# Two-layer transformer trunk with attention, a spectral convolution layer and feed-forwards

A Trainium2 kernel in Tile, and a series of changes to it. Each change is traced through the code, then its result is given.

The kernel streams weight blocks from HBM by `wload`, splits those of the projections and feed-forwards into a high and a low float32r part, and builds their products from three TensorE matmuls that accumulate in PSUM banks. Generators issue the main work block by block, and after each `yield` other than `"down"` the function `drive` steps background queues that issue ada sums, filter generation and evacuations by credit rates. ScalarE and VectorE evacuate the banks, normalise, gate and apply activations, while the large activations and their split parts live in 24 slots of tag `q4`. PSUM tiles come from rings over eight one-slot bank tags. Tracked dependencies between instructions, and the release of each tile after its last access, order the engines.

## The inputs

The reference program's inputs, by name, type and shape:

~~~text
x: float32 [1, 256, 2048]
c: float32 [1, 2048]
ctx: float32 [1, 256, 2048]
c_ctx: float32 [2048]
ada_w: float32 [2, 2048, 12288]
ada_b: float32 [2, 12288]
norm1_g: float32 [2, 2048]
norm2_g: float32 [2, 2048]
attn_w_in: float32 [1, 2048, 4608]
attn_w_out: float32 [1, 2048, 2048]
a_q_g: float32 [1, 64]
a_k_g: float32 [1, 64]
a_lam_q1: float32 [1, 64]
a_lam_k1: float32 [1, 64]
a_lam_q2: float32 [1, 64]
a_lam_k2: float32 [1, 64]
a_sub_g: float32 [1, 128]
b_q_g: float32 [1, 128]
b_k_g: float32 [1, 128]
b_sink: float32 [1, 8]
hy_w_in: float32 [1, 2048, 6144]
hy_b_in: float32 [1, 6144]
hy_sconv_w: float32 [1, 3, 6144]
hy_sconv_b: float32 [1, 6144]
hy_f_w0: float32 [1, 33, 64]
hy_f_b0: float32 [1, 64]
hy_f_w1: float32 [1, 64, 64]
hy_f_b1: float32 [1, 64]
hy_f_w2: float32 [1, 64, 64]
hy_f_b2: float32 [1, 64]
hy_f_freq: float32 [1, 64]
hy_f_w3: float32 [1, 64, 8192]
hy_d: float32 [1, 2, 2048]
hy_w_out: float32 [1, 2048, 2048]
ffn_w_gate: float32 [2, 2048, 5632]
ffn_w_val: float32 [2, 2048, 5632]
ffn_conv_w: float32 [2, 3, 5632]
ffn_conv_b: float32 [2, 5632]
ffn_w_down: float32 [2, 5632, 2048]
~~~

## The kernel

This version passes the check below. Parts that the changes do not touch are left out, as marked.

~~~python
import math
from collections import deque
from contextlib import ExitStack, nullcontext
import numpy as np
import concourse.bass as bass
import concourse.tile as tile
from concourse import mybir
from concourse.masks import make_identity
from concourse._compat import with_exitstack
F32 = mybir.dt.float32
F32R = mybir.dt.float32r
I32 = mybir.dt.int32
AF = mybir.ActivationFunctionType
ALU = mybir.AluOpType
AX = mybir.AxisListType
P = 128
D = 2048
T = 256
KT = D // P
NF = 5632
NFT = NF // P
NCH = NF // 512
GRID_W = 64
EPS = 1e-6
NEG = -1e30
QC = 2048
HEMB = 33
HW = 64
COLS = {}
def _col_layout():
    off = 0
    for name, n in (
        ("s", 2 * KT), ("ada_b", 2 * 96), ("n1", 2 * KT), ("n2", 2 * KT), ("hb", 48), ("hsw", 3 * 48),
        ("hsb", 48), ("hd", 2 * KT), ("cw", 2 * 3 * NFT), ("cb", 2 * NFT), ("subg", 1),
        ("fb", 3), ("freq", 1),
    ):
        COLS[name] = (off, n)
        off += n
    return off
NCOLS = _col_layout()
ROWS = {}
def _row_layout():
    off = 0
    for name, n in (("ga", 2 * 64), ("gb", 2 * 128), ("lam", 4 * 64), ("sink", 8)):
        ROWS[name] = (off, n)
        off += n
    return off
NROWS = _row_layout()
ADA_LATER = [(0, 2), (0, 3), (0, 4), (0, 5)] + [(1, j) for j in range(6)]
def _cols(v):
    v = np.asarray(v)
    return v.reshape(v.shape[:-1] + (-1, P)).transpose((v.ndim,) + tuple(range(v.ndim))).reshape(P, -1)
def _twice(v):
    return np.concatenate([v, v], axis=0)
def host_layout(i):
    a = {k: np.asarray(v) for k, v in i.items()}
    def tr(x):
        return np.ascontiguousarray(x[0].T.reshape(KT, P, T).transpose(1, 0, 2))
# ... lines 59 to 67 left out
    def blocks(w):
        w = w.reshape(w.shape[:-2] + (w.shape[-2] // 256, 2, P, w.shape[-1] // 512, 512))
        n = w.ndim - 5
        return w.transpose(tuple(range(n)) + (n, n + 3, n + 2, n + 1, n + 4))
# ... lines 72 to 88 left out
def constants():
    f32 = np.float32
    L = T
    def rope(dim):
        rows = L // GRID_W
        row = np.repeat(np.arange(rows, dtype=f32), GRID_W)
        col = np.tile(np.arange(GRID_W, dtype=f32), rows)
        n_f = dim // 4
        inv = (f32(10000.0) ** (-np.arange(n_f, dtype=f32) / f32(n_f))).astype(f32)
        ang = np.stack([row[:, None] * inv, col[:, None] * inv], axis=1).astype(np.float64)
        c, s = np.cos(ang), np.sin(ang)
        cc = np.stack([c, c], axis=2).reshape(L, dim)
        ss = np.stack([s, -s], axis=2).reshape(L, dim)
        return [v.reshape(2, P, dim).transpose(1, 0, 2).reshape(P, 2 * dim) for v in (cc, ss)]
# ... lines 103 to 132 left out
TAB = {"ca": 0, "sa": 128, "cb": 256, "sb": 512, "mask": 768}
MAGIC = 12582912.0
C1 = 6.28125
_r2 = 2.0 * math.pi - C1
C2 = float(np.float32(np.round(_r2 * 2.0**21) / 2.0**21))
C3 = float(np.float32(2.0 * math.pi - C1 - C2))
PI_F = 3.1415925
START_RATE = 2.0, 1.4
Q_RATE = 5.0
O_RATE = 4.0
KV_ADA, Q_ADA, O_ADA, HY_ADA, HO_ADA = 1.9, 0.7, 0.8, 0.45, 0.6
F0_ADA, F1_ADA = (0.7, 0.6), (0.4, 0.2)
EV_RATE, FLY, LAG = 1.0, 6, 4
DCS = (0, 1), (2,), (3,)
GAP = 3, 5
FILL1, FILL2 = 2.0, 0.8
F_RATE, HY_RATE, HO_RATE = 0.3, 1.2, 2.0
@with_exitstack
def trunk_kernel(ctx, tc, out, xT, cT, cols, rows, f_w0, f_w12, f_w3, ada_w, ada_t, w_in, w_out, hw_in, hw_out,
                 wg, wv, wd, k_tab, k_fg, k_z, k_decay):
    nc = tc.nc
    V, A, PE, SP, G = nc.vector, nc.scalar, nc.tensor, nc.sync, nc.gpsimd
    NQ4, NS2, NRAW, NW, NAR = 24, 7, 6, 3, 6
    pool = ctx.enter_context(tc.tile_pool(name="pool", bufs=1))
    psum = ctx.enter_context(tc.tile_pool(name="psum", bufs=1, space=bass.MemoryType.PSUM))
    dram = ctx.enter_context(tc.tile_pool(name="dram", bufs=1, space=bass.MemoryType.DRAM))
    uid = [0]
    def nm(s):
        uid[0] += 1
        return f"{s}{uid[0]}"
    def q4(shape, dt=F32, name="q"):
        return pool.tile(shape, dt, tag="q4", bufs=NQ4, name=nm(name))
    def s2(shape, dt=F32, name="s"):
        return pool.tile(shape, dt, tag="s2", bufs=NS2, name=nm(name))
    def s1(shape, dt=F32, name="u"):
        return pool.tile(shape, dt, tag="s1", bufs=6, name=nm(name))
    def er(name):
        return pool.tile([P, 512], F32, tag="er", bufs=4, name=nm(name))
    def tiny(shape, name="t"):
        return pool.tile(shape, F32, tag="tiny", bufs=40, name=nm(name))
    def small(n):
        return pool.tile([P, n], F32, tag="small", bufs=4, name=nm("m")) if n > 8 else tiny([P, n])
    lab = ["x"]
    class Ring:
        def __init__(self, *banks):
            self.banks = banks
            self.i = 0
        def __call__(self):
            b = self.banks[self.i % len(self.banks)]
            self.i += 1
            return psum.tile([P, 512], F32, tag=f"bank{b}", bufs=1, name=nm(f"ps{b}_{lab[0]}_"))
        def four(self):
            return [self() for _ in range(4)]
    LO4, HI4 = Ring(0, 1, 2, 3), Ring(4, 5, 6, 7)
    def keep(shape, name, dt=F32):
        return pool.tile(shape, dt, tag=name, name=nm(name))
# ... lines 189 to 197 left out
    def col(name, i=0, n=1):
        o, _ = COLS[name]
        return cst[:, o + i: o + i + n]
    def row(name, i=0, n=None):
        o, m = ROWS[name]
        return rw[:, o + i: o + i + (m if n is None else n)]
    V.memset(ones, 1.0)
    make_identity(nc, ident)
    class Bg:
        def __init__(self):
            self.q = deque()
            self.credit = 0.0
        def add(self, gen, name=None):
            self.q.append((gen, name))
        def step(self, rate):
            self.credit += rate
            while self.credit >= 1.0 and self.q:
                self.credit -= 1.0
                self.one()
            if not self.q:
                self.credit = 0.0
        def one(self):
            keep_ = lab[0]
            lab[0] = self.q[0][1] or "bg"
            try:
                next(self.q[0][0])
            except StopIteration:
                self.q.popleft()
            lab[0] = keep_
        def drain(self, name=None):
            while self.q and (name is None or any(n == name for _, n in self.q)):
                self.one()
    bg, ev_bg = Bg(), Bg()
    def need(*what):
        for lj in what:
            ada_bg.drain(lj)
    calm = [False]
    fill_bg, fill_rate = Bg(), [0.0]
    def drive(gen, rate, ada_rate=0.0):
        up = isinstance(ada_rate, tuple)
        for now in gen:
            if now == "down":
                up = False
                continue
            ada_bg.step(0.0 if calm[0] else ada_rate if not isinstance(ada_rate, tuple) else ada_rate[0] if up else ada_rate[1])
            ev_bg.step(EV_RATE)
            fill_bg.step(fill_rate[0])
            bg.step(rate)
    def wload(src, tag="raw"):
        raw = pool.tile([P, 2, 512], F32, tag=tag, bufs={"raw": NRAW, "araw": NAR}.get(tag, NW), name=nm(f"raw_{lab[0]}_"))
        SP.dma_start(raw, src)
        return raw
    def wsplit(raw):
        hi = pool.tile([P, 2, 512], F32R, tag="whi", bufs=NW, name=nm(f"whi_{lab[0]}_"))
        lo = pool.tile([P, 2, 512], F32R, tag="wlo", bufs=NW, name=nm(f"wlo_{lab[0]}_"))
        A.copy(hi, raw)
        V.tensor_tensor(lo, raw, hi, op=ALU.subtract)
        return hi, lo
    def products(terms):
        terms = list(terms)
        for p in range(3):
            for o, lh, ll, rh, rl, first, last in terms:
                PE.matmul(o, ll if p == 2 else lh, rl if p == 1 else rh, start=first and p == 0, stop=last and p == 2,
                          skip_group_check=True)
    def mm3(o, lh, ll, rh, rl, first, last, **kw):
        PE.matmul(o, lh, rh, start=first, stop=False, **kw)
        PE.matmul(o, lh, rl, start=False, stop=False, **kw)
        PE.matmul(o, ll, rh, start=False, stop=last, **kw)
    def turn(bank):
        for i in range(4):
            with tc.issue_after(last(PE)):
                PE.transpose(bank[:, i * P:(i + 1) * P], ident, ident)
    def split(hi, lo, src):
        A.copy(hi, src)
        V.tensor_tensor(lo, src, hi, op=ALU.subtract)
    def newton(y, v, n):
        t = small(n)
        V.tensor_scalar(t.bitcast(I32), v.bitcast(I32), 1, None, op0=ALU.logical_shift_right)
        V.tensor_scalar(y.bitcast(I32), t.bitcast(I32), -1, 0x5F1FFFF9, op0=ALU.mult, op1=ALU.add)
        V.tensor_tensor(t, y, y, op=ALU.mult)
        V.scalar_tensor_tensor(out=t, in0=t, scalar=-0.703952253, in1=v, op0=ALU.mult, op1=ALU.mult)
        V.scalar_tensor_tensor(out=y, in0=t, scalar=0.703952253 * 2.38924456, in1=y, op0=ALU.add, op1=ALU.mult)
        V.tensor_tensor(t, y, y, op=ALU.mult)
        V.tensor_tensor(t, t, v, op=ALU.mult)
        V.scalar_tensor_tensor(out=t, in0=t, scalar=-10.0 / 3.0, in1=t, op0=ALU.add, op1=ALU.mult)
        V.tensor_scalar(t, t, 0.375, 1.875, op0=ALU.mult, op1=ALU.add)
        V.tensor_tensor(y, y, t, op=ALU.mult)
    def rstd_of(accs, ps):
        pss = ps()
        n = len(accs)
        for tt in range(2):
            for i, a in enumerate(accs):
                PE.matmul(pss[:, tt: tt + 1], a[:, tt * P:(tt + 1) * P], ones[:, 0:1], start=i == 0, stop=i == n - 1)
        v = tiny([P, 2])
        V.tensor_scalar(v, pss[:, 0:2], 1.0 / D, EPS, op0=ALU.mult, op1=ALU.add)
        y = tiny([P, 2])
        newton(y, v, 2)
        pb = ps()
        dg = s2([P, T])
        for tt in range(2):
            V.tensor_scalar(dg[:, tt * P:(tt + 1) * P], ident, y[:, tt: tt + 1], None, op0=ALU.mult)
            PE.matmul(pb[:, tt * P:(tt + 1) * P], ones, dg[:, tt * P:(tt + 1) * P], start=True, stop=True)
        return pb[:, 0:T]
    def square_into(acc, x, first):
        if first:
            A.activation(acc, x, AF.Square)
        else:
            sq = s2([P, T])
            A.activation(sq, x, AF.Square)
            V.tensor_tensor(acc, acc, sq, op=ALU.add)
    class Normed:
        def __init__(self, xg, pb, gain, sh):
            self.a = (xg, pb, gain, sh)
            self.done = {}
        def get(self, g):
            if g not in self.done:
                xg, pb, gain, sh = self.a
                hi = q4([P, 4, T], F32R, "hhi")
                lo = q4([P, 4, T], F32R, "hlo")
                t = q4([P, 4, T], F32, "ht") if pb is not None else xg[g]
                for k in range(4):
                    kt = 4 * g + k
                    if pb is not None:
                        V.tensor_tensor(t[:, k], xg[g][:, k], pb, op=ALU.mult)
                    if g:
                        A.activation(t[:, k], t[:, k], AF.Identity, bias=sh[:, kt:kt + 1], scale=gain[:, kt:kt + 1])
                        A.copy(hi[:, k], t[:, k])
                    else:
                        A.activation(hi[:, k], t[:, k], AF.Identity, bias=sh[:, kt:kt + 1], scale=gain[:, kt:kt + 1])
                        V.tensor_scalar(t[:, k], t[:, k], gain[:, kt:kt + 1], sh[:, kt:kt + 1], op0=ALU.mult, op1=ALU.add)
                    V.tensor_tensor(lo[:, k], t[:, k], hi[:, k], op=ALU.subtract)
                self.done[g] = (hi, lo)
            return self.done[g]
        def all(self):
            return [self.get(g) for g in range(4)]
    sl = pool.tile([P, KT, 32], F32, tag="qs", bufs=2, name="sl")
# ... lines 334 to 341 left out
    V.tensor_copy(slat, sl[:, :, 0])
    def last(eng):
        return next(i for i in reversed(nc.cur_bb.bb.instructions) if i.engine == eng.engine)
    slB = keep([P, D], "slB")
    def spread_s(ps):
        for i in range(4):
            dg = s2([P, 512], F32, "dg")
            for k in range(4):
                A.activation(dg[:, k * P:(k + 1) * P], ident, AF.Copy, scale=slat[:, 4 * i + k:4 * i + k + 1])
            pb = ps()
            PE.matmul(pb, ones, dg, start=True, stop=True)
            A.copy(slB[:, i * 512:(i + 1) * 512], pb)
    class Ada:
        def __init__(self):
            self.todo, self.fly = deque(), deque()
            self.sums, self.done = {}, set()
            self.credit = 0.0
        def add(self, *what):
            for lj in what:
                self.todo.extend((lj, kt, h) for kt in range(KT) for h in range(2))
        def one(self):
            if self.todo:
                lj, kt, h = self.todo.popleft()
                raw = pool.tile([P, 1024], F32, tag="araw", bufs=NAR, name=nm("araw_ada_"))
                SP.dma_start(raw, ada_t[ADA_LATER.index(lj), kt, h])
                self.fly.append((raw, lj, kt, h))
                if len(self.fly) <= LAG:
                    return
            if self.fly:
                raw, lj, kt, h = self.fly.popleft()
                if lj not in self.sums:
                    self.sums[lj] = pool.tile([P, 2, KT], F32, tag="asum", bufs=2, name=nm("asum"))
                acc = self.sums[lj]
                with tc.issue_after(last(V)):
                    V.scalar_tensor_tensor(out=raw, in0=raw, scalar=1.0, in1=slB[:, h * 1024:(h + 1) * 1024],
                                           op0=ALU.mult, op1=ALU.mult, accum_out=acc[:, h, kt:kt + 1])
                if (kt, h) == (KT - 1, 1):
                    l, j = lj
                    V.tensor_tensor(acc[:, 0], acc[:, 0], acc[:, 1], op=ALU.add)
                    V.tensor_tensor(adaV[:, l, j], acc[:, 0], col("ada_b", l * 96 + j * KT, KT), op=ALU.add)
                    self.done.add(lj)
        def step(self, rate):
            self.credit += rate
            while self.credit >= 1.0 and (self.todo or self.fly):
                self.credit -= 1.0
                self.one()
            if not self.todo and not self.fly:
                self.credit = 0.0
        def drain(self, lj):
            while lj not in self.done:
                self.one()
    ada_bg = Ada()
    def gain_of(g, sc, name):
        a = pool.tile([P, KT], F32, tag="gain", bufs=2, name=nm(name))
        V.scalar_tensor_tensor(out=a, in0=sc, scalar=1.0, in1=g, op0=ALU.add, op1=ALU.mult)
        return a
    spec = [[dram.tile([P, 4, 512], F32, name=f"spec{o}{dc}") for dc in range(4)] for o in range(2)]
    def split_const(off, n, name, out=None):
        hi, lo = out or (q4([P, n], F32R, name + x) for x in "hl")
        for h in range(n // 512):
            t = s2([P, 512], F32, "fgt")
            c = slice(512 * h, 512 * h + 512)
            SP.dma_start(t, k_fg[:, off + 512 * h: off + 512 * h + 512])
            split(hi[:, c], lo[:, c], t)
        return hi, lo
    ftag = [LO4]
    layers = []
    def filter_net():
        zt = s2([HEMB, T])
        SP.dma_start(zt, k_z)
        w0 = s1([HEMB, HW])
        SP.dma_start(w0, f_w0)
        w12 = s2([HW, 4 * HW])
        SP.dma_start(w12[:, 0:2 * HW], f_w12)
# ... lines 416 to 418 left out
        for i in range(3):
# ... lines 420 to 429 left out
            V.tensor_scalar(u, u, PI_F, -PI_F, op0=ALU.min, op1=ALU.max)
            a = s2([m, T])
            A.activation(a, u, AF.Sin)
            yield
        V.memset(a[HW:, 0:1], 0.0)
        for src in range(2):
            if src:
                V.tensor_scalar(a[HW:], a[HW:], -1.0, None, op0=ALU.mult)
            hi, lo = (keep([P, T], f"fa{n}{src}", F32R) for n in "hl")
            split(hi, lo, a)
            layers.append((hi, lo))
    def filters(dcs, spare=False):
        if not dcs:
            return
        fhl = q4([P, 1024], F32R, "fm")
        split_const(0, 512, "f", (fhl[:, 0:512], fhl[:, 512:1024]))
        fh, fl = (fhl[:, i * 512:(i + 1) * 512].rearrange("p (t f) -> p t f", t=2) for i in range(2))
        w3v = f_w3.rearrange("w (o d c) -> w o d c", o=2, d=2)
        late = []
        def finish():
            for dst, sums in late:
                V.reciprocal(dst, sums)
            late.clear()
        def samples(o, dc, w3, dec, hl):
            nn = []
            for tt in range(2):
                ab = []
                for i, (sh, sl_) in enumerate(layers):
                    p = ftag[0]()
                    t = slice(tt * P, (tt + 1) * P)
                    mm3(p, sh[:, t], sl_[:, t], w3[0][:, o], w3[1][:, o], True, True)
                    h = s2([P, 512], F32, "hf")
                    V.tensor_tensor(h, p, dec[:, tt], op=ALU.mult)
                    split(hl[2 * i][:, tt], hl[2 * i + 1][:, tt], h)
                    A.activation(h, h, AF.Abs)
                    ab.append(h)
                    finish()
                    yield
                V.tensor_tensor(ab[0], ab[0], ab[1], op=ALU.max)
                nn.append(ab[0])
            V.tensor_tensor(nn[0], nn[0], nn[1], op=ALU.add)
            pn = ftag[0]()
            for c in range(4):
                PE.matmul(pn[:, c:c + 1], nn[0][:, c * P:(c + 1) * P], ones[:, 0:1], start=True, stop=True)
            late.append((invn[:, o, dc * 4:dc * 4 + 4], pn[:, 0:4]))
        def spectra(o, dc, hl):
            for half in range(2):
                so = q4([P, 2, 512], F32, "spo")
                xh, xl = hl[2 * half], hl[2 * half + 1]
                c = slice(half * P, (half + 1) * P)
                pe, po = ftag[0](), ftag[0]()
                mm3(pe, fh[:, 0, c], fl[:, 0, c], xh[:, 0], xl[:, 0], True, True)
                mm3(po, fh[:, 1, c], fl[:, 1, c], xh[:, 1], xl[:, 1], True, True)
                e = s2([P, 512], F32, "se")
                A.activation(e, pe, AF.Copy, scale=1.0 / (2 * T))
                V.scalar_tensor_tensor(out=so[:, 0], in0=po, scalar=1.0 / (2 * T), in1=e, op0=ALU.mult, op1=ALU.add)
                V.scalar_tensor_tensor(out=so[:, 1], in0=po, scalar=(half * 2 - 1) / (2 * T), in1=e, op0=ALU.mult,
                                       op1=ALU.subtract if half else ALU.add)
                yield
                A.dma_start(spec[o][dc][:, 2 * half:2 * half + 2], so)
        before = []
        for dc in dcs:
            if spare:
                w3 = pool.tile([P, 2, 512], F32, tag="araw", bufs=NAR, name=nm("w3"))
                dec = pool.tile([P, 2, 512], F32, tag="araw", bufs=NAR, name=nm("dec"))
            else:
                w3, dec = (q4([P, 2, 512], F32, "w3") for _ in range(2))
            for d in range(2):
                SP.dma_start(w3[d * HW:(d + 1) * HW], w3v[:, :, d, dc * 512:(dc + 1) * 512])
            SP.dma_start(dec, k_decay[:, :, dc * 512:(dc + 1) * 512])
            w3s = [q4([P, 2, 512], F32R, "w3s") for _ in range(2)]
            split(*w3s, w3)
            yield
            for o in range(2):
                hl = [q4([P, 2, 512], F32R, "fhl") for _ in range(4)]
                yield from samples(o, dc, w3s, dec, hl)
                if spare and before:
                    yield from spectra(*before.pop())
                before.append((o, dc, hl))
        if not spare:
            fill_rate[0] = 0.0
        finish()
        for b in before:
            yield from spectra(*b)
    def load_x(src, name):
        g = []
        for i in range(4):
            t = q4([P, 4, T], F32, name)
            SP.dma_start(t, src[:, 4 * i:4 * i + 4])
            g.append(t)
        return g
    def stream_norm(src, res):
        xg = load_x(src, "x0")
        res.extend(xg)
        yield
# ... lines 525 to 540 left out
    LAM_INIT = 0.8 - 0.6 * math.exp(0.0)
    mask = keep([P, 2, P], "mask")
    nlam = keep([P, 1], "lam")
    subg = keep([P, 1], "subg")
    def tA(i, tt):
        return tabA[:, (i * 2 + tt) * 64:(i * 2 + tt) * 64 + 64]
    def tB(i, tt):
        return tabB[:, (i * 2 + tt) * P:(i * 2 + tt) * P + P]
    def attn_tables():
# ... lines 550 to 574 left out
    def group_rstd(srcs, nh, n):
# ... lines 576 to 587 left out
        return [rs[:, b * nh:(b + 1) * nh] for b in range(m)]
    def rope(src, rs, nh, n, gain, cg_, sg_):
        w = nh * n
        xr = er("xr")
# ... lines 592 to 604 left out
    def in_proj(c0, banks, with_ctx):
        for hf in range(8):
            wh, wl = wsplit(wload(w_in[hf, c0 // 512]))
            terms = []
            for k2 in range(2):
                kt = hf * 2 + k2
                for b in range(len(banks)):
                    sh, sl_ = (hN if b < 2 else cN).get(kt // 4)
                    t = slice((b % 2) * P, (b % 2 + 1) * P)
                    terms.append((banks[b], sh[:, kt % 4, t], sl_[:, kt % 4, t], wh[:, k2], wl[:, k2], kt == 0, kt == KT - 1))
            products(terms)
            yield
    KTa = [q4([P, 2, 512], F32, "KTa") for _ in range(4)]
    KTb = q4([P, 2, 512], F32, "KTb")
    Va = [q4([P, 1024], F32, "Va") for _ in range(4)]
    Vb = q4([P, 4, 256], F32, "Vb")
    def transposes(ps, o, n):
        p = ps()
        for i in range(n):
            PE.transpose(p[:, i * P:(i + 1) * P], o[:, i * P:(i + 1) * P], ident)
        return p[:, 0:n * P].rearrange("p (n t) -> p n t", t=P)
    def evac_kv(kind, banks, ring, grp):
# ... lines 627 to 649 left out
    US, UT = Ring(2, 3, 4, 5), Ring(6, 7)
# ... lines 651 to 743 left out
    sel = keep([P, 2], "sel")
    V.tensor_tensor(sel, ident[:, 0:2], ident[:, 32:34], op=ALU.add)
    V.tensor_tensor(sel, sel, ident[:, 64:66], op=ALU.add)
    V.tensor_tensor(sel, sel, ident[:, 96:98], op=ALU.add)
    AD, ST = Ring(4, 5), Ring(0, 1)
    ftag[0] = Ring(6, 7, 2, 3)
    g0, gc0 = (pool.tile([P, KT], F32, tag="gain", bufs=2, name=nm("g")) for _ in range(2))
    def ada_block(g):
        gs = slice(4 * g, 4 * g + 4)
        tags = ("raw", "whi", "raw", "wlo"), ("raw", "araw", "raw", "araw")
        for j in (1, 0):
            lab[0] = f"ada{j}{g}"
            pv = AD()
            for i in range(0, 8, 2):
                raws = [wload(ada_w[i + n, 4 * j + g], tags[g > 0][(i + n) % 4]) for n in range(2)]
                for q in range(4):
                    PE.matmul(pv[32 * q:32 * q + 32], sl[:, 2 * i + q], raws[q // 2][:, q % 2],
                              start=i == 0, stop=i == 6, tile_position=(0, 32 * q))
                yield
            st = s2([P, 512], F32, "adast")
            A.copy(st, pv)
            pt = AD()
            for b in range(4):
                PE.matmul(pt[:, 2 * b:2 * b + 2], st[:, b * P:(b + 1) * P], sel, start=True, stop=True)
            for s, dst in enumerate((adaV[:, 0, j, gs], cada[:, j, gs])):
                V.tensor_tensor(dst, pt[:, 0:8].rearrange("p (b s) -> p b s", s=2)[:, :, s], col("ada_b", j * KT + 4 * g, 4), op=ALU.add)
            if j == 1:
                for a, sc in ((g0, adaV[:, 0, 1, gs]), (gc0, cada[:, 1, gs])):
                    V.scalar_tensor_tensor(out=a[:, gs], in0=sc, scalar=1.0, in1=col("n1", 4 * g, 4), op0=ALU.add, op1=ALU.mult)
    bg.add(filter_net(), "filters")
# ... lines 774 to 837 left out
    QM = Ring(0, 1)
    for c, (kind, c0, grp) in enumerate((("a", 0, 0), ("a", 512, 1), ("b", 1024, 0), ("b", 1536, 1))):
# ... lines 840 to 843 left out
        for b in banks:
            t = pool.tile([P, 512], F32, tag="qs", bufs=2, name=nm("qs"))
# ... lines 846 to 850 left out
    def proj_out(w, passes, xsplit, gate, xs, accs, hook=lambda half, left: None):
        acc = pool.tile([P, T], F32, tag="sqacc", bufs=2, name=nm("sqacc"))
        accs.append(acc)
        def evac(final, half, banks, ct):
            g = half * 8 + ct
            xt = xs[g // 4][:, g % 4]
            V.scalar_tensor_tensor(out=xt, in0=banks[ct // 2][:, (ct % 2) * T:(ct % 2 + 1) * T], scalar=gate[:, g:g + 1], in1=xt, op0=ALU.mult, op1=ALU.add)
            if final and g < 12:
                square_into(acc, xt, g == 0)
            elif final:
                accs.append(s2([P, T], F32, "sq"))
                A.activation(accs[-1], xt, AF.Square)
        def term(banks, ct, wh, wl, k2, xh, xl, k, first, last):
            c = ct % 4
            return (banks[ct // 2][:, (ct % 2) * T:(ct % 2 + 1) * T], wh[:, k2, c * P:(c + 1) * P], wl[:, k2, c * P:(c + 1) * P],
                    xh[:, k], xl[:, k], first, last)
        for p, (order, rings) in enumerate(passes):
            final = p == len(passes) - 1
            n = len(order)
            for half in range(2):
                lab[0] = f"proj{p}{half}"
                banks = rings[half].four()
                if n > 3:
                    turn(banks[0])
                for i, kg in enumerate(order):
                    calm[0] = final and half == 1 and i == n - 1
                    if final:
                        hook(half, n - 1 - i)
                    xh, xl = xsplit(kg)
                    src = lambda sub, j: w[kg * 2 + sub, half * 2 + j]
                    if i < n - 1:
                        for sub in range(2):
                            for j in range(2):
                                wh, wl = wsplit(wload(src(sub, j)))
                                products(term(banks, j * 4 + c, wh, wl, k2, xh, xl, sub * 2 + k2,
                                              i == 0 and sub * 2 + k2 == 0 and c % 2 == 0, False)
                                         for k2 in range(2) for c in range(4))
                                yield
                    else:
                        for j in range(2):
                            ws = [wsplit(wload(src(sub, j))) for sub in range(2)]
                            for c in range(4):
                                ct = j * 4 + c
                                products([term(banks, ct, *ws[k // 2], k % 2, xh, xl, k, n == 1 and k == 0 and ct % 2 == 0, k == 3)
                                          for k in range(4)])
                                if c % 2:
                                    with tc.high_priority() if final else nullcontext():
                                        evac(final, half, banks, ct - 1)
                                        evac(final, half, banks, ct)
                                    yield
    def ffn(l, hN, xs, accs, hook=lambda half, left: None):
        prod = [None] * NCH
        def evac(ch, banks):
            for c in range(4):
                ft = ch * 4 + c
                g, v = banks[c][:, 0:T], banks[c][:, T:2 * T]
                cw = lambda k: col("cw", (l * 3 + k) * NFT + ft)
                t = s2([P, T], F32, "fg")
                A.activation(t, g, AF.Identity, bias=col("cb", l * NFT + ft), scale=cw(1))
                V.scalar_tensor_tensor(out=t[:, 1:], in0=g[:, :T - 1], scalar=cw(0), in1=t[:, 1:], op0=ALU.mult, op1=ALU.add)
                V.scalar_tensor_tensor(out=t[:, :T - 1], in0=g[:, 1:], scalar=cw(2), in1=t[:, :T - 1], op0=ALU.mult, op1=ALU.add)
                A.activation(t, t, AF.Gelu_apprx_tanh)
                V.tensor_tensor(prod[ch][:, c], t, v, op=ALU.mult)
                yield
        for ch in range(NCH):
            lab[0] = f"ffn{l}.{ch}"
            ring = HI4 if ch % 2 == 0 else LO4
            banks = ring.four()
            if ch in (1, 2, 5):
                turn(banks[0])
            for hf in range(8):
                calm[0] = ch == 0 and hf < 2
                hh, hl = hN.get(hf // 2)
                for i, w in enumerate((wg, wv)):
                    wh, wl = wsplit(wload(w[l, hf, ch]))
                    products((banks[c][:, i * T:(i + 1) * T], wh[:, kt % 2, c * P:(c + 1) * P], wl[:, kt % 2, c * P:(c + 1) * P],
                              hh[:, kt % 4], hl[:, kt % 4], kt == 0 and i == 0, kt == KT - 1)
                             for kt in (hf * 2, hf * 2 + 1) for c in range(4))
                    yield
            bg.drain()
            prod[ch] = q4([P, 4, T], F32, "prod")
            bg.add(evac(ch, banks), f"evf{ch}")
        def xsplit(kg):
            if kg == NCH - 1:
                bg.drain()
            hi = q4([P, 4, T], F32R, "ph")
            lo = q4([P, 4, T], F32R, "pl")
            split(hi, lo, prod[kg])
            return hi, lo
        need((l, 5))
        yield "down"
        yield from proj_out(wd[l], [(list(range(NCH)), (LO4, HI4))], xsplit, adaV[:, l, 5], xs, accs, hook)
    OUT_PASSES = [([0, 1, 2], (LO4, LO4)), ([3], (LO4, HI4))]
# ... lines 944 to 947 left out
    osp = {}
    def o_split(kg):
        while kg not in left:
            ev_bg.one()
        while left[kg]:
            bg.one()
        if kg not in osp:
            hi = q4([P, 4, T], F32R, "oh")
            lo = q4([P, 4, T], F32R, "ol")
            split(hi, lo, oT[kg])
            osp[kg] = (hi, lo)
        return osp[kg]
    def fill(dcs, at, rate):
        def hook(*now):
            ftag[0] = HI4 if now[0] == 0 else LO4
            if dcs and now == at:
                fill_bg.add(filters(dcs), "fill")
                fill_bg.one()
                fill_rate[0] = rate
        return hook
    def fill_steps(n):
        for _ in range(n):
            if fill_bg.q:
                with tc.issue_after(wait_for[0]):
                    fill_bg.one()
    wait_for = [None]
    def main_done():
        wait_for[0] = last(PE)
        fill_rate[0] = 0.0
    need((0, 2))
    drive(proj_out(w_out, OUT_PASSES, o_split, adaV[:, 0, 2], xs, accs, fill(DCS[1], (0, 0), FILL1)), O_RATE, O_ADA)
    need((0, 2), (0, 3), (0, 4))
    g2 = gain_of(col("n2", 0, KT), adaV[:, 0, 4], "g2")
    main_done()
    fill_steps(GAP[0])
    with tc.high_priority():
        hN = Normed(xs, rstd_of(accs, LO4), g2, adaV[:, 0, 3])
    fill_steps(GAP[1])
    with tc.high_priority():
        hN.get(0)
    fill_steps(40)
    accs = []
    drive(ffn(0, hN, xs, accs, fill(DCS[2], (1, 4), FILL2)), F_RATE, F0_ADA)
    need((1, 0), (1, 1))
    g1 = gain_of(col("n1", KT, KT), adaV[:, 1, 1], "g1")
    main_done()
    fill_steps(GAP[0])
    with tc.high_priority():
        hN = Normed(xs, rstd_of(accs, LO4), g1, adaV[:, 1, 0])
    fill_steps(GAP[1])
    with tc.high_priority():
        hN.get(0)
    fill_steps(40)
    xsp = dram.tile([P, KT, T], F32, name="xsp")
    for g in range(4):
        SP.dma_start(xsp[:, 4 * g:4 * g + 4], xs[g])
    dih, dil = split_const(512, 1024, "di")
    dh, dl, ih, il = dih[:, 0:512], dil[:, 0:512], dih[:, 512:1024], dil[:, 512:1024]
    zb = keep([P, 48], "zb")
    V.tensor_tensor(zb, col("hb", 0, 48), col("hsw", 48, 48), op=ALU.mult)
    V.tensor_tensor(zb, zb, col("hsb", 0, 48), op=ALU.add)
    zs = {}
    def hy_proj(dc, part):
        lab[0] = f"hy{dc}{part}"
        banks = [LO4() for _ in range(2)]
        c0 = part * D + dc * 512
        for hf in range(8):
            wh, wl = wsplit(wload(hw_in[hf, c0 // 512]))
            hh, hl = hN.get(hf // 2)
            products((banks[c // 2][:, (c % 2) * T:(c % 2 + 1) * T], wh[:, kt % 2, c * P:(c + 1) * P], wl[:, kt % 2, c * P:(c + 1) * P],
                      hh[:, kt % 4], hl[:, kt % 4], kt == 0 and c % 2 == 0, kt == KT - 1)
                     for kt in (hf * 2, hf * 2 + 1) for c in range(4))
            yield
        z = q4([P, 4, T], F32, f"z{part}")
        zs[dc, part] = z
        for c in range(4):
            ct = part * KT + dc * 4 + c
            u = s2([P, T], F32, "hu")
            b = banks[c // 2][:, (c % 2) * T:(c % 2 + 1) * T]
            sw = lambda k: col("hsw", k * 48 + ct)
            A.activation(u, b, AF.Identity, bias=col("hb", ct))
            A.activation(z[:, c], b, AF.Identity, bias=zb[:, ct:ct + 1], scale=sw(1))
            V.scalar_tensor_tensor(out=z[:, c, 1:], in0=u[:, :T - 1], scalar=sw(0), in1=z[:, c, 1:], op0=ALU.mult, op1=ALU.add)
            V.scalar_tensor_tensor(out=z[:, c, :T - 1], in0=u[:, 1:], scalar=sw(2), in1=z[:, c, :T - 1], op0=ALU.mult, op1=ALU.add)
    def hy_conv(dc, o, u, gate):
        sp = [q4([P, 2, 512], F32, "sp") for _ in range(2)]
        for i in range(2):
# ... lines 1035 to 1082 left out
        for st in yt:
            p = HI4()
            for c in range(4):
                PE.transpose(p[:, c * P:(c + 1) * P], st[:, c * P:(c + 1) * P], ident)
            pt.append(p)
        yield
        for c in range(4):
            ct = dc * 4 + c
            t = s2([P, T], F32, "gt")
            A.activation(t, u[:, c], AF.Copy, scale=col("hd", o * KT + ct))
            for p, th in zip(pt, (t[:, 0:P], t[:, T - 1:P - 1:-1])):
                V.scalar_tensor_tensor(out=th, in0=p[:, c * P:(c + 1) * P], scalar=invn[:, o, ct:ct + 1], in1=th, op0=ALU.mult, op1=ALU.add)
            V.tensor_tensor(gate[:, c], t, gate[:, c], op=ALU.mult)
            if c % 2:
                yield
    h2s = {}
    def convs(dc):
        yield from hy_conv(dc, 0, zs[dc, 0], zs[dc, 1])
        yield from hy_conv(dc, 1, zs[dc, 1], zs[dc, 2])
        z = zs.pop((dc, 2))
        hi, lo = q4([P, 4, T], F32R, "h2h"), q4([P, 4, T], F32R, "h2l")
        for k in range(0, 4, 2):
            split(hi[:, k:k + 2], lo[:, k:k + 2], z[:, k:k + 2])
        h2s[dc] = hi, lo
    for dc in range(4):
        for part in range(3):
            drive(hy_proj(dc, part), HY_RATE, HY_ADA)
        bg.drain()
        bg.add(convs(dc), f"conv{dc}")
    def h2split(kg):
        while kg not in h2s:
            bg.one()
        return h2s[kg]
    xs = []
    for g in range(4):
        t = q4([P, 4, T], F32, "xs")
        SP.dma_start(t, xsp[:, 4 * g:4 * g + 4])
        xs.append(t)
    accs = []
    need((1, 2))
    drive(proj_out(hw_out, OUT_PASSES, h2split, adaV[:, 1, 2], xs, accs), HO_RATE, HO_ADA)
    need((1, 3), (1, 4))
    g2 = gain_of(col("n2", KT, KT), adaV[:, 1, 4], "g2b")
    with tc.high_priority():
        hN = Normed(xs, rstd_of(accs, LO4), g2, adaV[:, 1, 3])
        hN.get(0)
# ... lines 1129 to 1131 left out
_INS = ["xT", "cT", "cols", "rows", "f_w0", "f_w12", "f_w3", "ada_w", "ada_t", "w_in", "w_out", "hw_in", "hw_out",
        "wg", "wv", "wd", "k_tab", "k_fg", "k_z", "k_decay"]
def kernel(**inputs):
    import concourse.bacc as _bacc
    from concourse.bass_utils import run_bass_kernel_spmd as _run
    arrays = host_layout(inputs)
    nc = _bacc.Bacc("TRN2", target_bir_lowering=False, num_devices=1, dynamic_dma_scratch_size=1024)
    aps = {n: nc.dram_tensor(n, arrays[n].shape, mybir.dt.from_np(arrays[n].dtype), kind="ExternalInput").ap() for n in _INS}
    o = nc.dram_tensor("out", (P, KT, T), F32, kind="ExternalOutput").ap()
    with tile.TileContext(nc) as tc:
        trunk_kernel(tc, o, **aps)
    r = _run(nc, [{n: arrays[n] for n in _INS}], core_ids=[0])
    y = np.asarray(r.results[0]["out"])
    return np.ascontiguousarray(y.transpose(1, 0, 2).reshape(D, T).T).reshape(1, T, D)
~~~

## The check

Each version is built for the chip and then run in the instruction-level simulator with its race detector on. The run must end, and the outputs must be finite and agree with the reference within bounds. A version can fail by a data race (a PSUM bank conflict among them), a semaphore race, a deadlock, NaN or inf, wrong values, a read of memory that it has not written, or a refusal by the build. The simulator fills memory that was never written with NaN and refuses most reads of bytes that still belong to an earlier tile. Tile gives a tile its slot at its first write; tiles of one tag take their slots in the order in which the code first writes them, while other ready work may be reordered; a deadlock over slots is found when the kernel is built.

## Change 1, to the kernel above

This one passes the check and is taken as given; a later change starts from it.

~~~diff
--- before.py
+++ after.py
@@ -265,8 +265,7 @@
         PE.matmul(o, ll, rh, start=False, stop=last, **kw)
     def turn(bank):
         for i in range(4):
-            with tc.issue_after(last(PE)):
-                PE.transpose(bank[:, i * P:(i + 1) * P], ident, ident)
+            PE.transpose(bank[:, i * P:(i + 1) * P], ident, ident)
     def split(hi, lo, src):
         A.copy(hi, src)
         V.tensor_tensor(lo, src, hi, op=ALU.subtract)
@@ -274,14 +273,17 @@
         t = small(n)
         V.tensor_scalar(t.bitcast(I32), v.bitcast(I32), 1, None, op0=ALU.logical_shift_right)
         V.tensor_scalar(y.bitcast(I32), t.bitcast(I32), -1, 0x5F1FFFF9, op0=ALU.mult, op1=ALU.add)
-        V.tensor_tensor(t, y, y, op=ALU.mult)
-        V.scalar_tensor_tensor(out=t, in0=t, scalar=-0.703952253, in1=v, op0=ALU.mult, op1=ALU.mult)
-        V.scalar_tensor_tensor(out=y, in0=t, scalar=0.703952253 * 2.38924456, in1=y, op0=ALU.add, op1=ALU.mult)
-        V.tensor_tensor(t, y, y, op=ALU.mult)
-        V.tensor_tensor(t, t, v, op=ALU.mult)
-        V.scalar_tensor_tensor(out=t, in0=t, scalar=-10.0 / 3.0, in1=t, op0=ALU.add, op1=ALU.mult)
-        V.tensor_scalar(t, t, 0.375, 1.875, op0=ALU.mult, op1=ALU.add)
-        V.tensor_tensor(y, y, t, op=ALU.mult)
+        G.tensor_tensor(t, y, y, op=ALU.mult)
+        G.tensor_tensor(t, t, v, op=ALU.mult)
+        G.tensor_scalar(t, t, -0.703952253, 0.703952253 * 2.38924456, op0=ALU.mult, op1=ALU.add)
+        G.tensor_tensor(y, y, t, op=ALU.mult)
+        G.tensor_tensor(t, y, y, op=ALU.mult)
+        G.tensor_tensor(t, t, v, op=ALU.mult)
+        u = small(n)
+        G.tensor_scalar(u, t, 0.375, -1.25, op0=ALU.mult, op1=ALU.add)
+        G.tensor_tensor(u, u, t, op=ALU.mult)
+        G.tensor_scalar(u, u, 1.875, None, op0=ALU.add)
+        G.tensor_tensor(y, y, u, op=ALU.mult)
     def rstd_of(accs, ps):
         pss = ps()
         n = len(accs)
@@ -295,7 +297,7 @@
         pb = ps()
         dg = s2([P, T])
         for tt in range(2):
-            V.tensor_scalar(dg[:, tt * P:(tt + 1) * P], ident, y[:, tt: tt + 1], None, op0=ALU.mult)
+            A.activation(dg[:, tt * P:(tt + 1) * P], ident, AF.Copy, scale=y[:, tt: tt + 1])
             PE.matmul(pb[:, tt * P:(tt + 1) * P], ones, dg[:, tt * P:(tt + 1) * P], start=True, stop=True)
         return pb[:, 0:T]
     def square_into(acc, x, first):
~~~

## Change 2, to the kernel above

This one passes the check and is taken as given; a later change starts from it.

~~~diff
--- before.py
+++ after.py
@@ -1014,9 +1014,11 @@
         for hf in range(8):
             wh, wl = wsplit(wload(hw_in[hf, c0 // 512]))
             hh, hl = hN.get(hf // 2)
-            products((banks[c // 2][:, (c % 2) * T:(c % 2 + 1) * T], wh[:, kt % 2, c * P:(c + 1) * P], wl[:, kt % 2, c * P:(c + 1) * P],
-                      hh[:, kt % 4], hl[:, kt % 4], kt == 0 and c % 2 == 0, kt == KT - 1)
-                     for kt in (hf * 2, hf * 2 + 1) for c in range(4))
+            for k2 in range(2):
+                kt = hf * 2 + k2
+                for c in range(4):
+                    mm3(banks[c // 2][:, (c % 2) * T:(c % 2 + 1) * T], wh[:, k2, c * P:(c + 1) * P], wl[:, k2, c * P:(c + 1) * P],
+                        hh[:, kt % 4], hl[:, kt % 4], kt == 0 and c % 2 == 0, kt == KT - 1, skip_group_check=True)
             yield
         z = q4([P, 4, T], F32, f"z{part}")
         zs[dc, part] = z
@@ -1095,23 +1097,23 @@
             V.tensor_tensor(gate[:, c], t, gate[:, c], op=ALU.mult)
             if c % 2:
                 yield
-    h2s = {}
     def convs(dc):
         yield from hy_conv(dc, 0, zs[dc, 0], zs[dc, 1])
         yield from hy_conv(dc, 1, zs[dc, 1], zs[dc, 2])
-        z = zs.pop((dc, 2))
-        hi, lo = q4([P, 4, T], F32R, "h2h"), q4([P, 4, T], F32R, "h2l")
-        for k in range(0, 4, 2):
-            split(hi[:, k:k + 2], lo[:, k:k + 2], z[:, k:k + 2])
-        h2s[dc] = hi, lo
     for dc in range(4):
         for part in range(3):
             drive(hy_proj(dc, part), HY_RATE, HY_ADA)
         bg.drain()
         bg.add(convs(dc), f"conv{dc}")
+    h2s = {}
     def h2split(kg):
-        while kg not in h2s:
-            bg.one()
+        if kg == 3:
+            bg.drain()
+        if kg not in h2s:
+            hi = q4([P, 4, T], F32R, "h2h")
+            lo = q4([P, 4, T], F32R, "h2l")
+            split(hi, lo, zs[kg, 2])
+            h2s[kg] = (hi, lo)
         return h2s[kg]
     xs = []
     for g in range(4):
~~~

## Change 3, on top of change 2

~~~diff
--- before.py
+++ after.py
@@ -1014,11 +1014,9 @@
         for hf in range(8):
             wh, wl = wsplit(wload(hw_in[hf, c0 // 512]))
             hh, hl = hN.get(hf // 2)
-            for k2 in range(2):
-                kt = hf * 2 + k2
-                for c in range(4):
-                    mm3(banks[c // 2][:, (c % 2) * T:(c % 2 + 1) * T], wh[:, k2, c * P:(c + 1) * P], wl[:, k2, c * P:(c + 1) * P],
-                        hh[:, kt % 4], hl[:, kt % 4], kt == 0 and c % 2 == 0, kt == KT - 1, skip_group_check=True)
+            products((banks[c // 2][:, (c % 2) * T:(c % 2 + 1) * T], wh[:, kt % 2, c * P:(c + 1) * P], wl[:, kt % 2, c * P:(c + 1) * P],
+                      hh[:, kt % 4], hl[:, kt % 4], kt == 0 and c % 2 == 0, kt == KT - 1)
+                     for kt in (hf * 2, hf * 2 + 1) for c in range(4))
             yield
         z = q4([P, 4, T], F32, f"z{part}")
         zs[dc, part] = z
~~~

This change replaces the `mm3` loop in `hy_proj` with one `products` call per weight block, issuing all high-by-high matmuls before the two correction passes. Two things are to be checked: whether the `start` matmul of each even `c` clears its bank before any product of either half lands there, and whether `wh` and `wl` stay held until the third pass has read them.

`products` first makes its terms a list, then walks it three times. For `hf == 0` the list holds `kt` 0 with `c` 0 to 3, then `kt` 1. `start=first and p == 0` is true only for `kt` 0 with `c` 0 and 2, one for each of the two banks. Columns 256 to 511 of a bank are first written by the odd `c` that follows, and the second and third walks come later still. Tile serialises the accesses to one bank of a tile, so the scheduler keeps this order. The Trainium skill, "PSUM — Partial Sum Buffer", states that the start clears the bits of the whole bank and that matmuls complete in program order. The odd half's first product overwrites, and each output then gathers 16 x 3 = 48 products.

`wh` is the left operand in walks one and two, and `wl` in walk three, so a block issues 16 matmul reads of `wh` and 8 of `wl`. All 24 are issued before the `yield`, with no background step between them. A tile is released only after its last access. Tags `whi` and `wlo` have three slots each, and no matmul of a block needs a later block's tile, so a fourth `wsplit` waits on work that can run.

Verdict: it passes the check.

Result: the version passed the check.

## Change 4, on top of change 1

This one passes the check and is taken as given; a later change starts from it.

~~~diff
--- before.py
+++ after.py
@@ -137,7 +137,7 @@
 C2 = float(np.float32(np.round(_r2 * 2.0**21) / 2.0**21))
 C3 = float(np.float32(2.0 * math.pi - C1 - C2))
 PI_F = 3.1415925
-START_RATE = 2.0, 1.4
+START_RATE = 2.0, 1.0
 Q_RATE = 5.0
 O_RATE = 4.0
 KV_ADA, Q_ADA, O_ADA, HY_ADA, HO_ADA = 1.9, 0.7, 0.8, 0.45, 0.6
@@ -243,8 +243,8 @@
             ev_bg.step(EV_RATE)
             fill_bg.step(fill_rate[0])
             bg.step(rate)
-    def wload(src, tag="raw"):
-        raw = pool.tile([P, 2, 512], F32, tag=tag, bufs={"raw": NRAW, "araw": NAR}.get(tag, NW), name=nm(f"raw_{lab[0]}_"))
+    def wload(src):
+        raw = pool.tile([P, 2, 512], F32, tag="raw", bufs=NRAW, name=nm(f"raw_{lab[0]}_"))
         SP.dma_start(raw, src)
         return raw
     def wsplit(raw):
@@ -398,8 +398,9 @@
         V.scalar_tensor_tensor(out=a, in0=sc, scalar=1.0, in1=g, op0=ALU.add, op1=ALU.mult)
         return a
     spec = [[dram.tile([P, 4, 512], F32, name=f"spec{o}{dc}") for dc in range(4)] for o in range(2)]
-    def split_const(off, n, name, out=None):
-        hi, lo = out or (q4([P, n], F32R, name + x) for x in "hl")
+    def split_const(off, n, name):
+        hi = q4([P, n], F32R, name + "h")
+        lo = q4([P, n], F32R, name + "l")
         for h in range(n // 512):
             t = s2([P, 512], F32, "fgt")
             c = slice(512 * h, 512 * h + 512)
@@ -443,9 +444,7 @@
     def filters(dcs, spare=False):
         if not dcs:
             return
-        fhl = q4([P, 1024], F32R, "fm")
-        split_const(0, 512, "f", (fhl[:, 0:512], fhl[:, 512:1024]))
-        fh, fl = (fhl[:, i * 512:(i + 1) * 512].rearrange("p (t f) -> p t f", t=2) for i in range(2))
+        fh, fl = (t.rearrange("p (t f) -> p t f", t=2) for t in split_const(0, 512, "f"))
         w3v = f_w3.rearrange("w (o d c) -> w o d c", o=2, d=2)
         late = []
         def finish():
@@ -607,14 +606,12 @@
     def in_proj(c0, banks, with_ctx):
         for hf in range(8):
             wh, wl = wsplit(wload(w_in[hf, c0 // 512]))
-            terms = []
             for k2 in range(2):
                 kt = hf * 2 + k2
                 for b in range(len(banks)):
                     sh, sl_ = (hN if b < 2 else cN).get(kt // 4)
                     t = slice((b % 2) * P, (b % 2 + 1) * P)
-                    terms.append((banks[b], sh[:, kt % 4, t], sl_[:, kt % 4, t], wh[:, k2], wl[:, k2], kt == 0, kt == KT - 1))
-            products(terms)
+                    mm3(banks[b], sh[:, kt % 4, t], sl_[:, kt % 4, t], wh[:, k2], wl[:, k2], kt == 0, kt == KT - 1)
             yield
     KTa = [q4([P, 2, 512], F32, "KTa") for _ in range(4)]
     KTb = q4([P, 2, 512], F32, "KTb")
@@ -752,12 +749,11 @@
     g0, gc0 = (pool.tile([P, KT], F32, tag="gain", bufs=2, name=nm("g")) for _ in range(2))
     def ada_block(g):
         gs = slice(4 * g, 4 * g + 4)
-        tags = ("raw", "whi", "raw", "wlo"), ("raw", "araw", "raw", "araw")
         for j in (1, 0):
             lab[0] = f"ada{j}{g}"
             pv = AD()
             for i in range(0, 8, 2):
-                raws = [wload(ada_w[i + n, 4 * j + g], tags[g > 0][(i + n) % 4]) for n in range(2)]
+                raws = [wload(ada_w[i + n, 4 * j + g]) for n in range(2)]
                 for q in range(4):
                     PE.matmul(pv[32 * q:32 * q + 32], sl[:, 2 * i + q], raws[q // 2][:, q % 2],
                               start=i == 0, stop=i == 6, tile_position=(0, 32 * q))
@@ -918,7 +914,7 @@
             lab[0] = f"ffn{l}.{ch}"
             ring = HI4 if ch % 2 == 0 else LO4
             banks = ring.four()
-            if ch in (1, 2, 5):
+            if ch in (1, 5):
                 turn(banks[0])
             for hf in range(8):
                 calm[0] = ch == 0 and hf < 2
@@ -962,7 +958,7 @@
     def fill(dcs, at, rate):
         def hook(*now):
             ftag[0] = HI4 if now[0] == 0 else LO4
-            if dcs and now == at:
+            if now == at:
                 fill_bg.add(filters(dcs), "fill")
                 fill_bg.one()
                 fill_rate[0] = rate
@@ -1003,8 +999,8 @@
     xsp = dram.tile([P, KT, T], F32, name="xsp")
     for g in range(4):
         SP.dma_start(xsp[:, 4 * g:4 * g + 4], xs[g])
-    dih, dil = split_const(512, 1024, "di")
-    dh, dl, ih, il = dih[:, 0:512], dil[:, 0:512], dih[:, 512:1024], dil[:, 512:1024]
+    dh, dl = split_const(512, 512, "d")
+    ih, il = split_const(1024, 512, "i")
     zb = keep([P, 48], "zb")
     V.tensor_tensor(zb, col("hb", 0, 48), col("hsw", 48, 48), op=ALU.mult)
     V.tensor_tensor(zb, zb, col("hsb", 0, 48), op=ALU.add)
@@ -1097,23 +1093,23 @@
             V.tensor_tensor(gate[:, c], t, gate[:, c], op=ALU.mult)
             if c % 2:
                 yield
-    h2s = {}
     def convs(dc):
         yield from hy_conv(dc, 0, zs[dc, 0], zs[dc, 1])
         yield from hy_conv(dc, 1, zs[dc, 1], zs[dc, 2])
-        z = zs.pop((dc, 2))
-        hi, lo = q4([P, 4, T], F32R, "h2h"), q4([P, 4, T], F32R, "h2l")
-        for k in range(0, 4, 2):
-            split(hi[:, k:k + 2], lo[:, k:k + 2], z[:, k:k + 2])
-        h2s[dc] = hi, lo
     for dc in range(4):
         for part in range(3):
             drive(hy_proj(dc, part), HY_RATE, HY_ADA)
         bg.drain()
         bg.add(convs(dc), f"conv{dc}")
+    h2s = {}
     def h2split(kg):
-        while kg not in h2s:
-            bg.one()
+        if kg == 3:
+            bg.drain()
+        if kg not in h2s:
+            hi = q4([P, 4, T], F32R, "h2h")
+            lo = q4([P, 4, T], F32R, "h2l")
+            split(hi, lo, zs[kg, 2])
+            h2s[kg] = (hi, lo)
         return h2s[kg]
     xs = []
     for g in range(4):
~~~

## Change 5, to the kernel above

~~~diff
--- before.py
+++ after.py
@@ -145,7 +145,7 @@
 EV_RATE, FLY, LAG = 1.0, 6, 4
 DCS = (0, 1), (2,), (3,)
 GAP = 3, 5
-FILL1, FILL2 = 2.0, 0.8
+FILL1, FILL2 = 1.0, 0.8
 F_RATE, HY_RATE, HO_RATE = 0.3, 1.2, 2.0
 @with_exitstack
 def trunk_kernel(ctx, tc, out, xT, cT, cols, rows, f_w0, f_w12, f_w3, ada_w, ada_t, w_in, w_out, hw_in, hw_out,
@@ -438,7 +438,7 @@
             hi, lo = (keep([P, T], f"fa{n}{src}", F32R) for n in "hl")
             split(hi, lo, a)
             layers.append((hi, lo))
-    def filters(dcs, spare=False):
+    def filters(dcs, spare=False, flow=False):
         if not dcs:
             return
         fhl = q4([P, 1024], F32R, "fm")
@@ -503,14 +503,17 @@
             for o in range(2):
                 hl = [q4([P, 2, 512], F32R, "fhl") for _ in range(4)]
                 yield from samples(o, dc, w3s, dec, hl)
-                if spare and before:
+                if (spare or flow) and before:
                     yield from spectra(*before.pop())
                 before.append((o, dc, hl))
-        if not spare:
+        if not spare and not flow:
             fill_rate[0] = 0.0
         finish()
         for b in before:
             yield from spectra(*b)
+        if flow:
+            fill_rate[0] = 0.0
+            turn(ftag[0]())
     def load_x(src, name):
         g = []
         for i in range(4):
@@ -957,11 +960,16 @@
             split(hi, lo, oT[kg])
             osp[kg] = (hi, lo)
         return osp[kg]
-    def fill(dcs, at, rate):
+    def both(*hooks):
+        def hook(*now):
+            for h in hooks:
+                h(*now)
+        return hook
+    def fill(dcs, at, rate, flow=False):
         def hook(*now):
             ftag[0] = HI4 if now[0] == 0 else LO4
             if dcs and now == at:
-                fill_bg.add(filters(dcs), "fill")
+                fill_bg.add(filters(dcs, flow=flow), "fill")
                 fill_bg.one()
                 fill_rate[0] = rate
         return hook
@@ -975,19 +983,14 @@
         wait_for[0] = last(PE)
         fill_rate[0] = 0.0
     need((0, 2))
-    drive(proj_out(w_out, OUT_PASSES, o_split, adaV[:, 0, 2], xs, accs, fill(DCS[1], (0, 0), FILL1)), O_RATE, O_ADA)
+    drive(proj_out(w_out, OUT_PASSES, o_split, adaV[:, 0, 2], xs, accs), O_RATE, O_ADA)
     need((0, 2), (0, 3), (0, 4))
     g2 = gain_of(col("n2", 0, KT), adaV[:, 0, 4], "g2")
-    main_done()
-    fill_steps(GAP[0])
     with tc.high_priority():
         hN = Normed(xs, rstd_of(accs, LO4), g2, adaV[:, 0, 3])
-    fill_steps(GAP[1])
-    with tc.high_priority():
         hN.get(0)
-    fill_steps(40)
     accs = []
-    drive(ffn(0, hN, xs, accs, fill(DCS[2], (1, 4), FILL2)), F_RATE, F0_ADA)
+    drive(ffn(0, hN, xs, accs, both(fill(DCS[1], (0, 8), FILL1, True), fill(DCS[2], (1, 4), FILL2))), F_RATE, F0_ADA)
     need((1, 0), (1, 1))
     g1 = gain_of(col("n1", KT, KT), adaV[:, 1, 1], "g1")
     main_done()
~~~

This change moves the `DCS[1]` filter fill from the `w_out` projection into the down projection of `ffn(0, ...)`, adding a `flow` mode and a combined hook `both`. Two things are to be checked: whether the `q4` slots hold the filter's tiles while `prod` and `xs` are live, and whether the filter's `HI4` tiles, including `pn`, are released so that half 1 can take those banks.

`xsplit` keeps no cache, so all 11 `prod` tiles stay held for half 1, beside four `xs`. The hook at (0, 8) fires at `i == 2`, after eight yields. It writes `fhl`, `dec` and two `w3s`, all needed past order 0; samples at yields 9 and 10 write four `hl`. That makes 11 + 4 + 1 + 1 + 2 + 4 = 23 `q4` slots.

At `i == 3` `hi` takes the 24th and `lo` has none. `hi` is read by the instruction that writes `lo`. The `hl` tiles go only in `spectra`, after order 1's samples, whose own `hl` stand behind `lo` in the tag's order. This alone closes no circle, since `dec` and both `w3s` go after order 1's sample matmuls and `h`, which need no `q4` slot.

Odd chunks leave 0.8 in `bg.credit`; even ones empty the queue and reset it, so chunk 10 leaves 0. At 0.3 per yield, where the credit at yield 10 rounds to just under 1, `evac` reaches `c` of 2 at yield 11 and `c` of 3 at yield 14. `drive` steps the fill ahead of `bg`: its third `p` wants the bank of `c` 2 at yield 11 and its fourth that of `c` 3 at yield 12. Each `h` precedes `evac`'s `t` for that bank in `s2`: `p` waits for the bank, the bank for `evac`, `t` for `h`, `h` for `p`. This circle stands ahead of `lo` in the code, and `pn` is never reached.

Verdict: it deadlocks.

Result: the version deadlocked.

~~~text
DeadlockException: Deadlock detected!
Tile ps6_fill_2083_12286 (needed by I-12287, InstMatmult from kernel.py::263) is waiting for a slot of tag 'bank6' of pool 'psum' (bufs=1); all of that tag's slots are held by ps6_ffn0.10_1949_11322.
Tile ps7_fill_2090_12334 (needed by I-12335, InstMatmult from kernel.py::263) is waiting for a slot of tag 'bank7' of pool 'psum' (bufs=1); all of that tag's slots are held by ps7_ffn0.10_1950_11323.
Tile whi_proj00_2117_12488 (needed by I-12490, InstTensorCopy from kernel.py::253) is waiting for a slot of tag 'whi' of pool 'pool' (bufs=3); all of that tag's slots are held by whi_proj00_2095_12349, whi_proj00_2105_12400, whi_proj00_2112_12448.
[cut]
~~~

## Change 6, on top of change 4

~~~diff
--- before.py
+++ after.py
@@ -606,12 +606,14 @@
     def in_proj(c0, banks, with_ctx):
         for hf in range(8):
             wh, wl = wsplit(wload(w_in[hf, c0 // 512]))
+            terms = []
             for k2 in range(2):
                 kt = hf * 2 + k2
                 for b in range(len(banks)):
                     sh, sl_ = (hN if b < 2 else cN).get(kt // 4)
                     t = slice((b % 2) * P, (b % 2 + 1) * P)
-                    mm3(banks[b], sh[:, kt % 4, t], sl_[:, kt % 4, t], wh[:, k2], wl[:, k2], kt == 0, kt == KT - 1)
+                    terms.append((banks[b], sh[:, kt % 4, t], sl_[:, kt % 4, t], wh[:, k2], wl[:, k2], kt == 0, kt == KT - 1))
+            products(terms)
             yield
     KTa = [q4([P, 2, 512], F32, "KTa") for _ in range(4)]
     KTb = q4([P, 2, 512], F32, "KTb")
~~~

This change makes `in_proj` collect its terms for each weight block and issue them through `products` instead of calling `mm3` for each term. Two things are to be checked: whether each bank in `banks` gets exactly one `start` matmul, ahead of all its other products, and whether `wh`, `wl` and the tiles from `hN` and `cN` remain valid until the last pass reads them.

`in_proj` lists, for each block, `kt` of `hf * 2` over every `b`, then the next `kt`, and `products` walks that list three times. The flag is `kt == 0` and the matmul takes `start=first and p == 0`. Each entry of `banks` so receives one `start`, in the first walk of `hf == 0`, ahead of its `kt` 1 product and of both later walks; the other seven blocks pass none. By the Trainium skill, "PSUM — Partial Sum Buffer", the start clears the bank's bits and overwrites, and later matmuls, complete in program order, add. Each bank gathers 16 x 3 = 48 products.

Walks one and three read `wh`, walk two reads `wl`; `sh` serves the first two and `sl_` the third. All are issued before the `yield`, and a tile is released only after its last access, so three slots of `whi` and `wlo` cannot be reused early. Both `kt` of a block share `kt // 4`, and `get` is still reached for `hN` before `cN`. The `q4` first writes keep their order, and `done` hands later blocks the same tiles.

Verdict: it passes the check.

Result: the version passed the check.
